# A change to a kernel

A Trainium2 kernel in Tile. Each change is traced through the code before it is run; then its result is given, and at the end why.

## The inputs

From the reference program:

~~~python
D_MODEL = 1024
BATCH = 1
SEQ = 2048
DEPTH = 1
HEAD_DIM = 64
N_HEADS = 8
N_KV_HEADS = 2
GROUP = N_HEADS // N_KV_HEADS
WINDOW = 128
BLOCK = 128
ATTN_SCALE = HEAD_DIM ** -0.5
ATTN_WIDTH = N_HEADS * HEAD_DIM
KV_WIDTH = N_KV_HEADS * HEAD_DIM
CONV_GROUPS = 8
CONV_WIDTH = CONV_GROUPS * 64
CONV_K = 3
IN_WIDTH = ATTN_WIDTH + 2 * KV_WIDTH + 3 * CONV_WIDTH + 2 * D_MODEL
D_FF = 2816
FFN_CONV_K = 3
NORM_EPS = 1e-5
kernel_name = "hybrid_swa_sink_shortconv_gated_convffn"
_drawn_inputs = setup_inputs
def setup_inputs(seed: int = 0) -> dict:
    key = jax.random.key(seed)
    ks = jax.random.split(key, 16)
    f32 = jnp.float32
    def nrm(k, shape, scale):
        return jax.random.normal(k, shape, f32) * scale
    return {
        "x": nrm(ks[0], (BATCH, SEQ, D_MODEL), 1.0),
        "mix_norm": 1.0 + nrm(ks[1], (DEPTH, D_MODEL), 0.02),
        "w_in": nrm(ks[2], (DEPTH, D_MODEL, IN_WIDTH), D_MODEL ** -0.5),
        "b_in": nrm(ks[3], (DEPTH, IN_WIDTH), 0.02),
        "sinks": nrm(ks[4], (DEPTH, N_HEADS), 0.5),
        "conv_w": nrm(ks[5], (DEPTH, CONV_K, CONV_WIDTH), CONV_K ** -0.5),
        "w_attn_branch": nrm(ks[6], (DEPTH, ATTN_WIDTH, D_MODEL), ATTN_WIDTH ** -0.5),
        "w_conv_branch": nrm(ks[7], (DEPTH, CONV_WIDTH, D_MODEL), CONV_WIDTH ** -0.5),
        "w_out": nrm(ks[8], (DEPTH, D_MODEL, D_MODEL), D_MODEL ** -0.5),
        "ffn_norm": 1.0 + nrm(ks[9], (DEPTH, D_MODEL), 0.02),
        "w_up": nrm(ks[10], (DEPTH, D_MODEL, 2 * D_FF), D_MODEL ** -0.5),
        "ffn_conv_w": nrm(ks[11], (DEPTH, FFN_CONV_K, 2 * D_FF), FFN_CONV_K ** -0.5),
        "w_down": nrm(ks[12], (DEPTH, D_FF, D_MODEL), D_FF ** -0.5),
        "final_norm": 1.0 + nrm(ks[13], (D_MODEL,), 0.02),
    }
def setup_inputs(seed=0):
    import zlib
    import numpy as np
    out = dict(_drawn_inputs(seed))
    spreads = {}
    factors = {'mix_norm': 2.742, 'sinks': 64.0, 'ffn_norm': 12.036, 'final_norm': 7.532, 'b_in': 3.412}
    for name, (base, spread) in spreads.items():
        noise = np.random.default_rng([zlib.crc32(name.encode()), seed]).standard_normal(out[name].shape)
        drawn = base * np.exp(spread * noise) if base else spread * noise
        out[name] = __import__('jax').numpy.asarray(drawn.astype(out[name].dtype))
    for name, factor in factors.items():
        out[name] = (out[name] * factor).astype(out[name].dtype)
    return out
~~~

## The kernel

This version passes the check below. Parts that the changes do not touch are left out, as marked.

~~~python
from contextlib import ExitStack
import concourse.bass as bass
import concourse.tile as tile
from concourse import mybir
from concourse._compat import with_exitstack
from concourse.masks import make_identity
F32 = mybir.dt.float32
F32R = mybir.dt.float32r
ALU = mybir.AluOpType
AF = mybir.ActivationFunctionType
AX = mybir.AxisListType
P = 128
S = 2048
D = 1024
T = 512
NCH = S // T
NT = T // P
KD = D // P
NH, HD, G = 8, 64, 4
DFF = 2816
NF = DFF // P
EPS = 1e-5
# ... lines 23 to 102 stand in the diff
    def tick():
        for e in list(later):
            e[0] -= 1
            if e[0] < 0:
                later.remove(e)
                e[1]()
    def weights(c, i):
        tick()
# ... lines 111 to 119 stand in the diff
        nc.tensor.matmul(ps, al, bh, start=False, stop=stop)
# ... lines 121 to 132 stand in the diff
            return ps
        t = tmp(f"r{name}")
        nc.vector.tensor_tensor(out=t, in0=ps, in1=rb, op=ALU.mult)
        return t
    def split(dh, dl, src):
        nc.scalar.copy(out=dh, in_=src)
        nc.vector.tensor_sub(out=dl, in0=src, in1=dh.bitcast(F32))
    def split_bias(dh, dl, src, b):
        nc.scalar.activation(out=dh, in_=src, func=AF.Identity, bias=b)
        nc.vector.scalar_tensor_tensor(out=dl, in0=src, scalar=b, in1=dh.bitcast(F32), op0=ALU.add, op1=ALU.subtract)
    def split_scale(dh, dl, src, g):
        nc.scalar.activation(out=dh, in_=src, func=AF.Copy, scale=g)
        nc.vector.scalar_tensor_tensor(out=dl, in0=src, scalar=g, in1=dh.bitcast(F32), op0=ALU.mult, op1=ALU.subtract)
    def square_sum(acc, src, k):
        if k == 0:
            nc.scalar.activation(out=acc, in_=src, func=AF.Square)
            return
# ... lines 150 to 157 stand in the diff
        parts = [acc, *more]
        for t in range(n):
            for i, a in enumerate(parts):
                nc.tensor.matmul(ps[:, t:t + 1], a[:, t * P:(t + 1) * P], ones, start=i == 0, stop=i == len(parts) - 1)
        ms = p_s.tile([P, NT], F32, name=f"ms{name}", tag="ms")
        r = p_s.tile([P, NT], F32, name=f"r{name}", tag="r")
        nc.vector.tensor_scalar(out=ms[:, :n], in0=ps[:, :n], scalar1=1.0 / D, scalar2=EPS, op0=ALU.mult, op1=ALU.add)
        nc.gpsimd.tensor_tensor(out=r[:, :n], in0=ms[:, :n], in1=nhalf[:, :n], op=ALU.pow)
        return r[:, :n]
    def rstd_row(r, name, copy=True):
        pb = psum(f"rb{name}")
        n = r.shape[-1]
        for t in range(n):
# ... lines 171 to 205 stand in the diff
        return st, xT
    def mixer_inputs(c, xT, st):
        if c:
            nc.scalar.copy(out=kT[:, :, 0:P], in_=kT[:, :, T:T + P].bitcast(F32))
            nc.scalar.copy(out=vt[:, 0, :, :], in_=vt[:, NT, :, :].bitcast(F32))
        q = p_16.tile([P, 2, 4, T], F32R, name=f"q{c}", tag="t16")
        vT = tmp(f"vT{c}")
        rb = None
        def take_k(ps):
            for kv in range(2):
                r = ROWS[kv]
                split_bias(kT[r, kv, P:], kT[r, 2 + kv, P:], ps[r, :], bc[r, I_K:I_K + 1])
                nc.scalar.copy(out=kT[ROWS[1 - kv], kv, P:], in_=kT[r, kv, P:].bitcast(F32))
        def take_v(ps):
            nc.scalar.activation(out=vT, in_=ps, func=AF.Identity, bias=bc[:, I_V:I_V + 1])
        def take_q(j, ps):
            for kv in range(2):
# ... lines 223 to 233 stand in the diff
            p0 = project(c, I_Q, xT, "q0_0")
            r = rstd_tokens(acc, "a0")
            p1 = project(c, I_Q + 1, xT, "q0_1")
            rb = rstd_row(r, "a0")
            take_k(scaled(pk, rb, "k0"))
            take_v(scaled(pv, rb, "v0"))
            take_q(0, scaled(p0, rb, "q0_0"))
            take_q(1, scaled(p1, rb, "q0_1"))
        else:
            take_k(project(c, I_K, xT, f"k{c}"))
            take_v(project(c, I_V, xT, f"v{c}"))
            for j in range(2):
                take_q(j, project(c, I_Q + j, xT, f"q{c}_{j}"))
        take_q(2, project(c, I_Q + 2, xT, f"q{c}_2", rb))
        pv = psum(f"vp{c}")
        for t in range(NT):
            nc.tensor.transpose(pv[:, t * P:(t + 1) * P], vT[:, t * P:(t + 1) * P], ident)
        split(vt[:, 1:, 0::3, :], vt[:, 1:, 1:3, :], pv.rearrange("p (t k d) -> p t k d", t=NT, k=2))
        take_q(3, project(c, I_Q + 3, xT, f"q{c}_3", rb))
        return q, rb
    def scores(c, q, b):
# ... lines 255 to 261 stand in the diff
            for kv in range(2):
                ps = psum(f"sc{c}_{b}_{hp}_{kv}").rearrange("p (h n) -> p h n", h=2)
                for h in range(2):
                    nc.tensor.matmul(ps[:, h, k0:], q[:, kv, hp * 2 + h, qs], kT[:, kv, keys], start=True, stop=False)
                    nc.tensor.matmul(ps[:, h, k0:], q[:, kv, hp * 2 + h, qs], kT[:, 2 + kv, keys], start=False, stop=True)
                nc.vector.scalar_tensor_tensor(out=ss[kv][:, hp * 2:hp * 2 + 2, k0:256], in0=ps[:, :, k0:],
                                               scalar=SCALE, in1=mask[:, None, k0:].to_broadcast([P, 2, 256 - k0]),
                                               op0=ALU.mult, op1=ALU.add)
        for kv in range(2):
            s = ss[kv]
            nm = f"{c}_{b}_{kv}"
            m = p_s.tile([P, G], F32, name=f"m{nm}", tag="m")
            den = p_s.tile([P, G], F32, name=f"den{nm}", tag="den")
            rden = p_s.tile([P, G], F32, name=f"rden{nm}", tag="rden")
            nc.vector.tensor_reduce(out=m, in_=s[:, :, k0:], axis=AX.X, op=ALU.max, negate=True)
            for g in range(G):
                nc.scalar.activation(out=s[:, g, k0:], in_=s[:, g, k0:], func=AF.Exp, bias=m[:, g:g + 1],
                                     accum_out=den[:, g:g + 1])
            nc.vector.reciprocal(out=rden, in_=den)
            nc.vector.tensor_tensor(out=s[:, :, k0:256], in0=s[:, :, k0:256],
                                    in1=rden[:, :, None].to_broadcast([P, G, 256 - k0]), op=ALU.mult)
        return ss
    def weights_to_keys(c, b, ss):
        pts = {}
        for kv in range(2):
            for kb in range(1 if c == 0 and b == 0 else 0, 2):
# ... lines 288 to 294 stand in the diff
    def attend(c, b, pts, attn):
        o = tmp(f"o{c}_{b}")
        for kv in range(2):
            po = psum(f"po{c}_{b}_{kv}")
            mms = [(vt[:, b + kb, 2 * kv:2 * kv + 2, :].rearrange("p a d -> p (a d)"), pt[:, i, :])
                   for (kv_, kb), pt in pts.items() if kv_ == kv for i in range(2)]
            for n, (v, p) in enumerate(mms):
                nc.tensor.matmul(po, v, p, start=n == 0, stop=n == len(mms) - 1)
            mine, other = ROWS[kv], ROWS[1 - kv]
            nc.scalar.copy(out=o[mine, :], in_=po[other, :])
            nc.vector.tensor_tensor(out=o[mine, :], in0=po[mine, :], in1=o[mine, :], op=ALU.add)
        bs = slice(b * P, (b + 1) * P)
        split(attn[:, 0, :, bs], attn[:, 1, :, bs], o.rearrange("p (g t) -> p g t", g=G))
    def conv_tiles(c, xT, rb, conv):
        for ct in range(4):
            ps = project(c, I_CC + ct, xT, f"cc{c}_{ct}", rb)
            cc = tmp(f"ccs{c}_{ct}")
            nc.scalar.activation(out=cc, in_=ps, func=AF.Identity, bias=bc[:, I_CC + ct:I_CC + ct + 1])
            yield
            ps = project(c, I_CX + ct, xT, f"cx{c}_{ct}", rb)
            u = tmp(f"u{c}_{ct}", T + 2)
            if c:
                nc.scalar.copy(out=u[:, 0:2], in_=uh[:, ct, :])
            else:
                nc.gpsimd.memset(u[:, 0:2], 0.0)
            nc.vector.scalar_tensor_tensor(out=u[:, 2:], in0=ps, scalar=bc[:, I_CX + ct:I_CX + ct + 1], in1=cc,
# ... lines 321 to 329 left out
            nc.vector.scalar_tensor_tensor(out=y, in0=ps, scalar=bc[:, I_CB + ct:I_CB + ct + 1], in1=y, op0=ALU.add,
                                           op1=ALU.mult)
            split(conv[:, 0, ct, :], conv[:, 1, ct, :], y)
            yield
    def gate(c, i, xT, rb):
        ps = project(c, i, xT, f"g{c}_{i}", rb)
        t = tmp(f"sg{c}_{i}")
        nc.scalar.activation(out=t, in_=ps, func=AF.Sigmoid, bias=bc[:, i:i + 1])
        return t
    def mixer(c, xT, st):
        q, rb = mixer_inputs(c, xT, st)
        attn = p_16.tile([P, 2, 4, T], F32R, name=f"attn{c}", tag="t16")
        conv = p_16.tile([P, 2, 4, T], F32R, name=f"conv{c}", tag="t16")
        fill = conv_tiles(c, xT, rb, conv)
        next(fill)
        ss = scores(c, q, 0)
        for _ in range(3):
            next(fill)
        for b in range(1, NT):
            nxt = scores(c, q, b)
            pts = weights_to_keys(c, b - 1, ss)
            next(fill)
            attend(c, b - 1, pts, attn)
            for _ in range(2 if b < NT - 1 else 1):
                next(fill)
            ss = nxt
        sa = gate(c, I_GA, xT, rb)
# ... lines 357 to 365 stand in the diff
            nsa = gate(c, I_GA + j + 1, xT, rb) if j < 7 else None
            product(pa, wt, range(4), pairs(attn, 4))
# ... lines 368 to 516 stand in the diff
            w_down, final_norm):
    import numpy as np
    f = {k: np.asarray(v) for k, v in locals().items() if k != "np"}
    def heads(a):
        return a.reshape((2, G, HD) + a.shape[1:]).swapaxes(0, 1).reshape(a.shape)
    def cols(a):
        return a.reshape(KD, P, -1, P).transpose(2, 1, 0, 3).reshape(-1, P, 1024)
    def down(g):
        a = f["w_down"][0][GROUPS[g][0] * P:(GROUPS[g][-1] + 1) * P]
        n = FG[g]
        return a.reshape(n, P, n, 8 // n, P).transpose(2, 1, 3, 0, 4).reshape(n, P, 1024)
    w_in0 = f["w_in"][0]
    w_in0 = np.concatenate([heads(w_in0[:, :512].T).T, w_in0[:, 512:]], axis=1)
    b_in0 = np.concatenate([heads(f["b_in"][0][:512]), f["b_in"][0][512:]])
    branch = np.concatenate([heads(f["w_attn_branch"][0]), f["w_conv_branch"][0]], axis=0)
    w = np.concatenate([cols(w_in0), cols(branch), cols(f["w_out"][0]), cols(f["w_up"][0])]
                       + [down(g) for g in range(len(FG))])
    return {
        "x": f["x"][0].reshape(NCH, T, KD, P).transpose(0, 2, 3, 1),
        "w": w,
        "bcol": b_in0.reshape(34, P).T,
        "g1": f["mix_norm"][0].reshape(KD, P).T,
        "g2": f["ffn_norm"][0].reshape(KD, P).T,
        "gf": f["final_norm"].reshape(KD, P).T,
        "cw": f["conv_w"][0].reshape(3, 4, P).transpose(2, 1, 0).reshape(P, 12),
        "fcw": f["ffn_conv_w"][0].reshape(3, 2 * NF, P).transpose(2, 1, 0).reshape(P, 6 * NF),
        "sinks": f["sinks"].reshape(1, NH),
    }
def kernel(**inputs):
# ... lines 546 to 553 left out
    for name in _INS:
        a = _np.ascontiguousarray(laid[name])
        arrays[f"in_{name}_dram"] = a
        args.append(nc.dram_tensor(f"in_{name}_dram", a.shape, _mybir.dt.from_np(a.dtype), kind="ExternalInput").ap())
    for i, (shape, dtype) in enumerate(_OUTS):
        dt = _mybir.dt.from_np(_np.dtype(dtype))
        args.append(nc.dram_tensor(f"out_{i}_dram", shape, dt, kind="ExternalOutput").ap())
# ... lines 561 to 564 left out
~~~

## The check

Each version is built for the chip and then run in the instruction-level simulator with its race detector on. The run must end, and the outputs must be finite and agree with the reference within bounds. A version can fail by a data race, a semaphore race, a deadlock, NaN or inf, wrong values, a read of memory that it has not written, or a refusal by the build. The simulator fills memory that was never written with NaN and refuses most reads of bytes that still belong to an earlier tile. Tile gives a tile its slot at its first write; tiles of one tag take their slots in the order in which the code first writes them, while other ready work may be reordered; a deadlock over slots is found when the kernel is built.

## Change 1, to the kernel above

~~~diff
--- before.py
+++ after.py
@@ -23,80 +23,102 @@
 SCALE = HD ** -0.5
 NEG = -1e30
 ROWS = [slice(0, HD), slice(HD, 2 * HD)]
-FG = [2, 4, 4, 4, 4, 4]
+FG = [4, 4, 4, 4, 4, 2]
 W_IN, W_BR, W_OUT, W_UP, W_DN = 0, 34, 42, 50, 94
 I_Q, I_K, I_V, I_CB, I_CC, I_CX, I_GA, I_GC = 0, 4, 5, 6, 10, 14, 18, 26
 GROUPS = [list(range(sum(FG[:i]), sum(FG[:i + 1]))) for i in range(len(FG))]
 def _dn_tiles(g):
     n = FG[g]
     return [W_DN + GROUPS[g][0] + i for i in range(n)], 8 // n
-def _ffn_steps():
-    steps = [("up", 0, f) for f in GROUPS[0]]
-    for g in range(len(GROUPS)):
-        nxt = GROUPS[g + 1] if g + 1 < len(GROUPS) else []
-        if nxt:
-            steps.append(("up", g + 1, nxt[0]))
-        steps.append(("down", g, None))
-        steps += [("up", g + 1, f) for f in nxt[1:]]
-    return steps
-FFN_STEPS = _ffn_steps()
-def _chunk_order():
+def _mixer_order():
     o = [I_K, I_V] + [I_Q + j for j in range(4)]
     for ct in range(4):
         o += [I_CC + ct, I_CX + ct, I_CB + ct]
     for j in range(8):
         o += [I_GA + j, I_GC + j, W_BR + j]
-    o += [W_OUT + i for i in range(8)]
-    for kind, g, f in FFN_STEPS:
-        o += [W_UP + f, W_UP + NF + f] if kind == "up" else _dn_tiles(g)[0]
+    return o + [W_OUT + i for i in range(8)]
+def _ffn_order():
+    o = []
+    for f in range(NF):
+        o.append(("A", f))
+        if f:
+            o.append(("S4", f - 1))
+        o += [("S21", f), ("S3", f)]
+    o.append(("S4", NF - 1))
+    for g in range(len(GROUPS)):
+        o += _dn_tiles(g)[0]
     return o
 @with_exitstack
 def layer_kernel(ctx: ExitStack, tc: tile.TileContext, x, w, bcol, g1, g2, gf, cw, fcw, sinks, out):
     nc = tc.nc
     const = ctx.enter_context(tc.tile_pool(name="const", bufs=1))
-    p_x = ctx.enter_context(tc.tile_pool(name="xT", bufs=1))
-    p_16 = ctx.enter_context(tc.tile_pool(name="t16", bufs=4))
-    p_wr = ctx.enter_context(tc.tile_pool(name="wr", bufs=2))
+    p_16 = ctx.enter_context(tc.tile_pool(name="t16", bufs=6))
     p_wh = ctx.enter_context(tc.tile_pool(name="wh", bufs=4))
-    p_4 = ctx.enter_context(tc.tile_pool(name="b4", bufs=8))
-    p_t = ctx.enter_context(tc.tile_pool(name="tmp", bufs=7))
-    p_r = ctx.enter_context(tc.tile_pool(name="rows", bufs=1))
     p_s = ctx.enter_context(tc.tile_pool(name="small", bufs=4))
     p_ps = ctx.enter_context(tc.tile_pool(name="ps", bufs=8, space=bass.MemoryType.PSUM))
+    p_d = ctx.enter_context(tc.tile_pool(name="dram", bufs=1, space=bass.MemoryType.DRAM))
+    pool = {}
     def psum(name):
         return p_ps.tile([P, 512], F32, name=name, tag="ps")
     def tmp(name, n=512):
-        return p_t.tile([P, n], F32, name=name, tag="tmp")
-    def load_stage(c):
-        st = p_16.tile([P, KD, T], F32, name=f"xst{c}", tag="t16")
-        for k in range(KD):
-            nc.sync.dma_start(out=st[:, k, :], in_=x[c, k])
-        return st
+        what = "tmp" if "tmp" in pool else "e"
+        return pool[what].tile([P, n], F32, name=name, tag=what)
+    def dram(name, shape, dt=F32):
+        return p_d.tile(shape, dt, name=name, tag=name)
     def load_const(ap, shape, name):
         t = const.tile(shape, F32, name=name)
         nc.sync.dma_start(out=t, in_=ap)
         return t
-    kT = const.tile([P, 4, P + T], F32R, name="kT")
-    vt = const.tile([P, NT + 1, 4, HD], F32R, name="vt")
-    uh = const.tile([P, 4, 2], F32, name="uh")
-    fh = const.tile([P, 2 * NF, 2], F32, name="fh")
-    fe = const.tile([P, 2 * NF, 2], F32, name="fe")
-    nc.gpsimd.memset(uh, 0.0)
-    nc.gpsimd.memset(kT[:, 2:, :].bitcast(F32), 0.0)
-    order = [(c, i) for c in range(NCH) for i in _chunk_order()]
+    h_d = [[dram(f"hd{c}_{k}", [P, T]) for k in range(KD)] for c in range(NCH)]
+    hn_d = [[dram(f"hnd{c}_{k}", [P, T]) for k in range(KD)] for c in range(NCH)]
+    up_d = [[dram(f"upd{d}_{i}", [P, 2, 4, T]) for i in range(7)] for d in range(2)]
+    act_d = [[[dram(f"actd{d}_{n}_{g}", [P, 2, FG[g], T]) for g in range(len(FG))] for n in range(2)]
+             for d in range(2)]
+    order = [(c, i) for c in range(NCH) for i in _mixer_order()] + [(NCH + d, i) for d in range(2) for i in _ffn_order()]
     ready = {}
+    pairs_raw = {}
     state = {"next": 0, "use": 0}
-    LOOK = 2
+    def raw_tile(name):
+        return pool["wr"].tile([P, 1024], F32, name=name, tag="wr")
     def fetch(parts=1):
         n = state["next"]
         state["next"] = n + 1
-        raw = p_wr.tile([P, 1024], F32, name=f"wr{n}", tag="wr")
         ready[n] = t = p_wh.tile([P, 2, 1024], F32R, name=f"wh{n}", tag="wh")
-        for i in range(parts):
-            cut = slice(i * 1024 // parts, (i + 1) * 1024 // parts)
-            nc.sync.dma_start(out=raw[:, cut], in_=w[order[n][1], :, cut])
+        where, i = order[n]
+        if isinstance(i, tuple):
+            yield fetch_sums(t, where, *i)
+            return
+        raw = raw_tile(f"wr{n}")
+        for p in range(parts):
+            cut = slice(p * 1024 // parts, (p + 1) * 1024 // parts)
+            nc.sync.dma_start(out=raw[:, cut], in_=w[i, :, cut])
             split(t[:, 0, cut], t[:, 1, cut], raw[:, cut])
             yield
+    def fetch_sums(t, where, kind, f):
+        lo, hi = slice(0, 512), slice(512, 1024)
+        nm = f"{where}_{f}"
+        if kind == "A":
+            r1, r2 = raw_tile(f"wra{nm}"), raw_tile(f"wrb{nm}")
+            pairs_raw[where, f] = [r1, r2]
+            nc.sync.dma_start(out=r1, in_=w[W_UP + f])
+            nc.sync.dma_start(out=r2, in_=w[W_UP + NF + f])
+            split(t[:, 0, :], t[:, 1, :], r1)
+        elif kind == "S21":
+            r1, r2 = pairs_raw[where, f]
+            s = raw_tile(f"ws{nm}")
+            pairs_raw[where, f].append(s)
+            nc.vector.tensor_tensor(out=s[:, hi], in0=r2[:, lo], in1=r2[:, hi], op=ALU.add)
+            nc.vector.tensor_tensor(out=s[:, lo], in0=s[:, hi], in1=r1[:, lo], op=ALU.add)
+            split(t[:, 0, :], t[:, 1, :], s)
+        elif kind == "S3":
+            r1, r2, s = pairs_raw[where, f]
+            s3 = pool["e"].tile([P, 512], F32, name=f"ws3{nm}", tag="e")
+            nc.vector.tensor_tensor(out=s3, in0=r1[:, lo], in1=r2[:, lo], op=ALU.add)
+            split(t[:, 0, lo], t[:, 1, lo], s3)
+            nc.vector.tensor_tensor(out=r2[:, lo], in0=s[:, lo], in1=r1[:, hi], op=ALU.add)
+        else:
+            r2 = pairs_raw.pop((where, f))[1]
+            split(t[:, 0, :], t[:, 1, :], r2)
     later = []
     def after(n, step):
         later.append([n, step])
@@ -111,9 +133,14 @@
         n = state["use"]
         assert order[n] == (c, i), (order[n], c, i)
         state["use"] = n + 1
-        while state["next"] <= min(n + LOOK, len(order) - 1):
+        look = 2 if c < NCH - 1 or (c == NCH - 1 and n + 3 < NCH * len(_mixer_order())) else 3
+        while state["next"] <= min(n + look, len(order) - 1):
+            if order[state["next"]][0] >= NCH and "e" not in pool:
+                break
             list(fetch())
-        return ready.pop(n).rearrange("p s (k n) -> p s k n", k=KD)
+        return ready.pop(n)
+    def wtile(c, i):
+        return weights(c, i).rearrange("p s (k n) -> p s k n", k=KD)
     def mm3(ps, ah, al, bh, bl, start, stop):
         nc.tensor.matmul(ps, ah, bh, start=start, stop=False)
         nc.tensor.matmul(ps, ah, bl, start=False, stop=False)
@@ -121,12 +148,12 @@
     def product(ps, wt, ws, srcs):
         for n, (wi, src) in enumerate(zip(ws, srcs)):
             mm3(ps, wt[:, 0, wi, :], wt[:, 1, wi, :], src[0], src[1], n == 0, n == len(srcs) - 1)
-    def pairs(t, n):
+    def pairs(t, n=4):
         return [(t[:, 0, k, :], t[:, 1, k, :]) for k in range(n)]
     def project(c, i, xT, name, rb=None):
-        wt = weights(c, i)
+        wt = wtile(c, i)
         ps = psum(name)
-        product(ps, wt, range(KD), pairs(xT, KD))
+        product(ps, wt, range(KD), [x for t in xT for x in pairs(t)])
         return scaled(ps, rb, name)
     def scaled(ps, rb, name):
         if rb is None:
@@ -150,8 +177,12 @@
         sq = tmp("sq")[:, :src.shape[-1]]
         nc.scalar.activation(out=sq, in_=src, func=AF.Square)
         nc.vector.tensor_tensor(out=acc, in0=acc, in1=sq, op=ALU.add)
+    def row_tile(name, tag, bufs=1):
+        if "rows" in pool:
+            return pool["rows"].tile([P, T], F32, name=name, tag=tag, bufs=bufs)
+        return pool["u"].tile([P, 2 * T + 2], F32, name=name, tag="u")[:, :T]
     def new_acc(name):
-        return p_r.tile([P, T], F32, name=name, tag="acc")
+        return row_tile(name, "acc")
     def rstd_tokens(acc, name, more=()):
         ps = psum(f"ss{name}")
         n = acc.shape[-1] // P
@@ -171,35 +202,42 @@
             nc.tensor.transpose(pb[:, t * P:(t + 1) * P], r[:, t:t + 1].to_broadcast([P, P]), ident)
         if not copy:
             return pb[:, :n * P]
-        rb = p_r.tile([P, T], F32, name=f"rbs{name}", tag="rb", bufs=2)
+        rb = row_tile(f"rbs{name}", "rb", 2)
         nc.scalar.copy(out=rb[:, :n * P], in_=pb[:, :n * P])
         return rb[:, :n * P]
     def rstd_later(acc, name, use, n=1):
         after(n, lambda: (lambda r: after(1, lambda: use(rstd_row(r, name))))(rstd_tokens(acc, name)))
-    def norm1_scale(c, st):
+    def norm1_sums(c):
         acc = new_acc(f"acca{c}")
         for k in range(KD):
-            square_sum(acc, st[:, k, :], k)
-        def scale(rb):
-            for k in range(KD):
-                nc.vector.scalar_tensor_tensor(out=st[:, k, :], in0=st[:, k, :], scalar=g1c[:, k:k + 1], in1=rb,
-                                               op0=ALU.mult, op1=ALU.mult)
-        rstd_later(acc, f"a{c}", scale)
-    def norm1_split(c, st):
-        xT = p_x.tile([P, 2, KD, T], F32R, name=f"xnT{c}", tag="xT")
+            t = tmp(f"xs{c}_{k}")
+            nc.sync.dma_start(out=t, in_=x[c, k])
+            square_sum(acc, t, k)
+            yield
+        rows = {}
+        rstd_later(acc, f"a{c}", lambda rb: rows.update(rb=rb))
+        yield rows
+    def norm1_split(c, rows):
+        xT = x_tiles(c)
         for k in range(KD):
-            split(xT[:, 0, k, :], xT[:, 1, k, :], st[:, k, :])
-        return xT
+            t = tmp(f"xn{c}_{k}")
+            nc.sync.dma_start(out=t, in_=x[c, k])
+            nc.vector.scalar_tensor_tensor(out=t, in0=t, scalar=g1c[:, k:k + 1], in1=rows["rb"], op0=ALU.mult,
+                                           op1=ALU.mult)
+            split(xT[k // 4][:, 0, k % 4, :], xT[k // 4][:, 1, k % 4, :], t)
+            yield xT
+    def x_tiles(c):
+        return [p_16.tile([P, 2, 4, T], F32R, name=f"xnT{c}_{i}", tag="t16") for i in range(2)]
     def first_loads():
         st = p_16.tile([P, KD, T], F32, name="xst0", tag="t16")
-        xT = p_x.tile([P, 2, KD, T], F32R, name="xnT0", tag="xT")
+        xT = x_tiles(0)
         fetches = [fetch(4), fetch(4)]
         for k in range(KD):
             if k % 2 == 0:
                 for f in fetches:
                     next(f)
             nc.sync.dma_start(out=st[:, k, :], in_=x[0, k])
-            split_scale(xT[:, 0, k, :], xT[:, 1, k, :], st[:, k, :], g1c[:, k:k + 1])
+            split_scale(xT[k // 4][:, 0, k % 4, :], xT[k // 4][:, 1, k % 4, :], st[:, k, :], g1c[:, k:k + 1])
         for f in fetches:
             list(f)
         list(fetch())
@@ -223,11 +261,11 @@
                 r = ROWS[kv]
                 split_bias(q[r, kv, j, :], q[ROWS[1 - kv], kv, j, :], ps[r, :], bc[r, I_Q + j:I_Q + j + 1])
         if c == 0:
-            wk, wv = weights(c, I_K), weights(c, I_V)
+            wk, wv = wtile(c, I_K), wtile(c, I_V)
             pk, pv = psum("k0"), psum("v0")
             for k in range(KD):
                 for wt, ps in ((wk, pk), (wv, pv)):
-                    mm3(ps, wt[:, 0, k, :], wt[:, 1, k, :], xT[:, 0, k, :], xT[:, 1, k, :], k == 0, k == KD - 1)
+                    mm3(ps, wt[:, 0, k, :], wt[:, 1, k, :], *pairs(xT[k // 4])[k % 4], k == 0, k == KD - 1)
             acc = new_acc("acca0")
             for k in range(KD):
                 square_sum(acc, st[:, k, :], k)
@@ -255,7 +293,7 @@
         k0 = P if c == 0 and b == 0 else 0
         keys = slice(b * P + k0, b * P + 256)
         qs = slice(b * P, (b + 1) * P)
-        ss = [p_4.tile([P, G, 257], F32, name=f"s{c}_{b}_{kv}", tag="b4") for kv in range(2)]
+        ss = [pool["b4"].tile([P, G, 257], F32, name=f"s{c}_{b}_{kv}", tag="b4") for kv in range(2)]
         for kv in range(2):
             nc.scalar.copy(out=ss[kv][:, :, 256], in_=sinkb[:, kv * G:(kv + 1) * G])
         for hp in range(2):
@@ -288,7 +326,7 @@
                 ps = psum(f"pt{c}_{b}_{kv}_{kb}")
                 for g in range(G):
                     nc.tensor.transpose(ps[:, g * P:(g + 1) * P], ss[kv][:, g, kb * P:(kb + 1) * P], ident)
-                pt = p_4.tile([P, 2, T], F32R, name=f"pts{c}_{b}_{kv}_{kb}", tag="b4")
+                pt = pool["b4"].tile([P, 2, T], F32R, name=f"pts{c}_{b}_{kv}_{kb}", tag="b4")
                 split(pt[:, 0, :], pt[:, 1, :], ps)
                 pts[kv, kb] = pt
         return pts
@@ -357,9 +395,11 @@
         pts = weights_to_keys(c, NT - 1, ss)
         sc = gate(c, I_GC, xT, rb)
         attend(c, NT - 1, pts, attn)
+        filler = fillers(c)
         merged = [p_16.tile([P, 2, 4, T], F32R, name=f"mg{c}_{i}", tag="t16") for i in range(2)]
         for j in range(8):
-            wt = weights(c, W_BR + j)
+            wt = wtile(c, W_BR + j)
+            next(filler, None)
             pc, pa = psum(f"brc{c}_{j}"), psum(f"bra{c}_{j}")
             product(pc, wt, range(4, 8), pairs(conv, 4))
             nc.vector.tensor_tensor(out=sc, in0=pc, in1=sc, op=ALU.mult)
@@ -368,149 +408,265 @@
             nc.vector.tensor_tensor(out=sa, in0=pa, in1=sa, op=ALU.mult)
             nc.vector.tensor_tensor(out=sa, in0=sa, in1=sc, op=ALU.add)
             split(merged[j // 4][:, 0, j % 4, :], merged[j // 4][:, 1, j % 4, :], sa)
+            next(filler, None)
             if j < 7:
                 sa, sc = nsa, gate(c, I_GC + j + 1, xT, rb)
         return merged
+    def fillers(c):
+        sums = norm1_sums(c + 1) if c + 1 < NCH else iter(())
+        ups = up_operands(0, (c - 2) * 2, (c - 1) * 2) if c >= 2 else iter(())
+        for i in range(16):
+            if i < 9:
+                rows = next(sums, None)
+                if rows is not None:
+                    next_rows[c + 1] = rows
+            next(ups, None)
+            yield
+        for _ in ups:
+            pass
     def load_h(c):
         hs = []
         for k in range(0, KD, 2):
-            t = p_4.tile([P, 2, T], F32, name=f"h{c}_{k}", tag="b4")
+            t = pool["b4"].tile([P, 2, T], F32, name=f"h{c}_{k}", tag="b4")
             for i in range(2):
                 nc.sync.dma_start(out=t[:, i, :], in_=x[c, k + i])
                 hs.append(t[:, i, :])
         return hs
     def out_proj(c, merged, hs):
-        hT = p_x.tile([P, 2, KD, T], F32R, name=f"hnT{c}", tag="xT")
         acc = new_acc(f"accb{c}")
+        fill = norm1_split(c + 1, next_rows.pop(c + 1)) if c + 1 < NCH else iter(())
+        xT = None
         for j in range(KD):
-            wt = weights(c, W_OUT + j)
+            wt = wtile(c, W_OUT + j)
             ps = psum(f"wo{c}_{j}")
-            product(ps, wt, range(KD), pairs(merged[0], 4) + pairs(merged[1], 4))
+            product(ps, wt, range(KD), pairs(merged[0]) + pairs(merged[1]))
             nc.vector.tensor_tensor(out=hs[j], in0=ps, in1=hs[j], op=ALU.add)
-            split_scale(hT[:, 0, j, :], hT[:, 1, j, :], hs[j], g2c[:, j:j + 1])
+            nc.sync.dma_start(out=h_d[c][j], in_=hs[j])
             square_sum(acc, hs[j], j)
-        return hT, acc
-    def ffn_edges():
-        w3 = fcwc.rearrange("p (f k) -> p f k", k=3)
-        t = p_s.tile([P, 2 * NF], F32, name="fet", tag="fet", bufs=1)
-        nc.vector.tensor_tensor(out=fe[:, :, 0], in0=fh[:, :, 1], in1=w3[:, :, 1], op=ALU.mult)
-        nc.vector.tensor_tensor(out=t, in0=fh[:, :, 0], in1=w3[:, :, 0], op=ALU.mult)
-        nc.vector.tensor_tensor(out=fe[:, :, 0], in0=fe[:, :, 0], in1=t, op=ALU.add)
-        nc.vector.tensor_tensor(out=fe[:, :, 1], in0=fh[:, :, 1], in1=w3[:, :, 0], op=ALU.mult)
-    def ffn_tap(c, ft, u):
-        w3 = [fcwc[:, ft * 3 + k:ft * 3 + k + 1] for k in range(3)]
-        a = tmp(f"a{c}_{ft}")
-        nc.scalar.activation(out=a, in_=u, func=AF.Copy, scale=w3[2])
-        nc.scalar.copy(out=fh[:, ft, :], in_=u[:, T - 2:])
-        nc.vector.scalar_tensor_tensor(out=a[:, 1:], in0=u[:, :T - 1], scalar=w3[1], in1=a[:, 1:], op0=ALU.mult,
-                                       op1=ALU.add)
-        nc.vector.scalar_tensor_tensor(out=a[:, 2:], in0=u[:, :T - 2], scalar=w3[0], in1=a[:, 2:], op0=ALU.mult,
-                                       op1=ALU.add)
-        if c:
-            nc.vector.tensor_tensor(out=a[:, 0:2], in0=a[:, 0:2], in1=fe[:, ft, :], op=ALU.add)
-        return a
-    def ffn(c, hT, acc, hs):
-        if c:
-            ffn_edges()
-        acts, st, xT, rb, facc = {}, None, None, None, None
+            xT = next(fill, None)
+        def norm2(rb):
+            for k in range(KD):
+                nc.vector.scalar_tensor_tensor(out=hs[k], in0=hs[k], scalar=g2c[:, k:k + 1], in1=rb, op0=ALU.mult,
+                                               op1=ALU.mult)
+                nc.sync.dma_start(out=hn_d[c][k], in_=hs[k])
+        if c + 1 < NCH:
+            rstd_later(acc, f"b{c}", norm2)
+        else:
+            norm2(rstd_row(rstd_tokens(acc, f"b{c}"), f"b{c}"))
+        return xT
+    def up_operands(d, first, last):
+        big = "b4" if "b4" in pool else "u"
+        def get(name, tag, dt=F32):
+            return pool[tag].tile([P, 2, T], dt, name=f"{name}{d}_{k}", tag=tag)
+        def out(src, places):
+            n = len(places)
+            hi, lo = (get(f"uo{s}{places[0]}_", big if big == "b4" else "a", F32R)[:, :n, :] for s in "hl")
+            split(hi, lo, src)
+            for i, place in enumerate(places):
+                nc.sync.dma_start(out=up_d[d][place][:, 0, k, :], in_=hi[:, i, :].bitcast(F32))
+                nc.sync.dma_start(out=up_d[d][place][:, 1, k, :], in_=lo[:, i, :].bitcast(F32))
+        for k in range(first, last):
+            b1, b2 = get("ub1_", big), get("ub2_", big)
+            for t, i, n, kk in ((b1, 0, 0, k), (b1, 1, 1, k + 4), (b2, 0, 1, k), (b2, 1, 0, k + 4)):
+                nc.sync.dma_start(out=t[:, i, :], in_=hn_d[2 * d + n][kk])
+            yield
+            t13 = get("ut_", big)
+            nc.vector.tensor_tensor(out=t13, in0=b1, in1=b2[:, 0:1, :].to_broadcast([P, 2, T]), op=ALU.subtract)
+            out(b2[:, 1:2, :], [1])
+            yield
+            nc.vector.scalar_tensor_tensor(out=b2[:, 0, :], in0=b1[:, 1, :], scalar=-1.0, in1=t13[:, 0, :], op0=ALU.mult,
+                                           op1=ALU.subtract)
+            nc.vector.scalar_tensor_tensor(out=b2[:, 1, :], in0=b2[:, 0, :], scalar=-1.0, in1=b2[:, 1, :], op0=ALU.mult,
+                                           op1=ALU.subtract)
+            out(b1, [0, 5])
+            yield
+            out(t13, [3, 4])
+            yield
+            out(b2, [2, 6])
+            yield
+    def load_up(d):
+        ts = []
+        for i in range(7):
+            p = p_16 if i < 6 else pool["x7"]
+            t = p.tile([P, 2, 4, T], F32R, name=f"upx{d}_{i}", tag="t16" if i < 6 else "x7")
+            nc.sync.dma_start(out=t.bitcast(F32), in_=up_d[d][i])
+            ts.append(t)
+        return ts
+    def up(d):
+        c = NCH + d
+        xs = load_up(d)
+        n1, n2 = slice(2, T + 2), slice(T + 2, 2 * T + 2)
+        def mms(bank, wt, half, xi, start, stop):
+            ws = wt[:, :, half * 512:(half + 1) * 512].rearrange("p s (k n) -> p s k n", k=4)
+            for k in range(4):
+                ah, al = ws[:, 0, k, :], ws[:, 1, k, :]
+                bh, bl = xs[xi][:, 0, k, :], xs[xi][:, 1, k, :]
+                nc.tensor.matmul(bank, ah, bh, start=start and k == 0, stop=False, skip_group_check=True)
+                nc.tensor.matmul(bank, ah, bl, start=False, stop=False, skip_group_check=True)
+                nc.tensor.matmul(bank, al, bh, start=False, stop=stop and k == 3, skip_group_check=True)
+        def new_u(f, what):
+            ft = f + (NF if what == "v" else 0)
+            u = pool["u"].tile([P, 2 * T + 2], F32, name=f"u{what}{d}_{f}", tag="u")
+            if d == 0:
+                nc.gpsimd.memset(u[:, 0:2], 0.0)
+            else:
+                nc.scalar.copy(out=u[:, 0:2], in_=fh[:, ft, :])
+            return u
+        def taps(u, f, what):
+            ft = f + (NF if what == "v" else 0)
+            if d == 0:
+                nc.scalar.copy(out=fh[:, ft, :], in_=u[:, 2 * T:])
+            a = pool["a"].tile([P, 2 * T], F32, name=f"a{what}{d}_{f}", tag="a")
+            w3 = [fcwc[:, ft * 3 + k:ft * 3 + k + 1] for k in range(3)]
+            nc.scalar.activation(out=a, in_=u[:, 2:], func=AF.Copy, scale=w3[2])
+            for k in (1, 0):
+                nc.vector.scalar_tensor_tensor(out=a, in0=u[:, k:k + 2 * T], scalar=w3[k], in1=a, op0=ALU.mult,
+                                               op1=ALU.add)
+            return a
+        def finish(p, s4):
+            f = p["f"]
+            mms(p["z"], s4, 0, 5, False, True)
+            nc.vector.tensor_tensor(out=p["g"][:, n2], in0=p["z"], in1=p["g"][:, n2], op=ALU.add)
+            mms(p["x"], s4, 1, 6, False, True)
+            nc.scalar.copy(out=p["v"][:, n1], in_=p["x"])
+            ag = taps(p["g"], f, "g")
+            nc.scalar.activation(out=ag, in_=ag, func=AF.Silu)
+            av = taps(p["v"], f, "v")
+            nc.vector.tensor_tensor(out=av, in0=ag, in1=av, op=ALU.mult)
+            g = next(i for i, fs in enumerate(GROUPS) if f in fs)
+            i = f - GROUPS[g][0]
+            for n in range(2):
+                hi, lo = (pool["e"].tile([P, T], F32R, name=f"ac{s}{d}_{f}_{n}", tag="e") for s in "hl")
+                split(hi, lo, av[:, n * T:(n + 1) * T])
+                nc.sync.dma_start(out=act_d[d][n][g][:, 0, i, :], in_=hi.bitcast(F32))
+                nc.sync.dma_start(out=act_d[d][n][g][:, 1, i, :], in_=lo.bitcast(F32))
+        prev = None
+        for f in range(NF):
+            x_, y_, z_ = (psum(f"up{b}{d}_{f}") for b in "xyz")
+            p = {"f": f, "x": x_, "z": z_, "g": new_u(f, "g")}
+            wt = weights(c, ("A", f))
+            mms(x_, wt, 0, 0, True, False)
+            nc.scalar.copy(out=p["g"][:, n1], in_=x_)
+            mms(y_, wt, 1, 1, True, True)
+            nc.vector.tensor_tensor(out=p["g"][:, n1], in0=y_, in1=p["g"][:, n1], op=ALU.add)
+            if prev:
+                finish(prev, weights(c, ("S4", f - 1)))
+            wt = weights(c, ("S21", f))
+            mms(x_, wt, 0, 2, False, False)
+            nc.scalar.copy(out=p["g"][:, n2], in_=x_)
+            mms(z_, wt, 1, 3, True, False)
+            p["v"] = new_u(f, "v")
+            mms(x_, weights(c, ("S3", f)), 0, 4, False, False)
+            nc.scalar.copy(out=p["v"][:, n2], in_=x_)
+            nc.vector.tensor_tensor(out=p["v"][:, n2], in0=z_, in1=p["v"][:, n2], op=ALU.add)
+            prev = p
+        finish(prev, weights(c, ("S4", NF - 1)))
+    def down(d):
+        c = NCH + d
+        hs = []
+        for n in range(2):
+            t = p_16.tile([P, KD, T], F32, name=f"hr{d}_{n}", tag="t16")
+            for k in range(KD):
+                nc.sync.dma_start(out=t[:, k, :], in_=h_d[2 * d + n][k])
+            hs.append([t[:, k, :] for k in range(KD)])
+        fill = up_operands(1, 0, 4) if d == 0 else iter(())
+        def load_act(g):
+            ts = []
+            for n in range(2):
+                t = p_16.tile([P, 2, FG[g], T], F32R, name=f"act{d}_{n}_{g}", tag="t16")
+                nc.sync.dma_start(out=t.bitcast(F32), in_=act_d[d][n][g])
+                ts.append(t)
+            return ts
+        def one(g, acts, wt, per, j, n, accs):
+            k = FG[g]
+            ps = psum(f"dn{d}_{g}_{j}_{n}")
+            product(ps, wt, range(j % per * k, (j % per + 1) * k), pairs(acts[n], k))
+            nc.vector.tensor_tensor(out=hs[n][j], in0=ps, in1=hs[n][j], op=ALU.add)
+            if accs:
+                square_sum(accs[n], hs[n][j], j)
         last = len(GROUPS) - 1
-        for kind, g, f in FFN_STEPS:
-            if kind == "up":
-                if f == GROUPS[g][0]:
-                    if g == last and c + 1 < NCH:
-                        st = load_stage(c + 1)
-                    acts[g] = p_16.tile([P, 2, 4, T], F32R, name=f"act{c}_{g}", tag="t16")
-                if g == last and f == GROUPS[g][1] and c + 1 < NCH:
-                    norm1_scale(c + 1, st)
-                i = f - GROUPS[g][0]
-                pg = project(c, W_UP + f, hT, f"up{c}_{f}")
-                r = rstd_tokens(acc, f"b{c}") if rb is None else None
-                pu = project(c, W_UP + NF + f, hT, f"up{c}_{NF + f}")
-                if rb is None:
-                    rb = rstd_row(r, f"b{c}")
-                ga = ffn_tap(c, f, scaled(pg, rb, f"ug{c}_{f}"))
-                nc.scalar.activation(out=ga, in_=ga, func=AF.Silu)
-                va = ffn_tap(c, NF + f, scaled(pu, rb, f"uv{c}_{f}"))
-                nc.vector.tensor_tensor(out=va, in0=ga, in1=va, op=ALU.mult)
-                split(acts[g][:, 0, i, :], acts[g][:, 1, i, :], va)
+        nxt = load_act(0)
+        for g in range(len(GROUPS)):
+            acts = nxt
+            if g < last:
+                nxt = load_act(g + 1)
+            tiles, per = _dn_tiles(g)
+            if g < last:
+                for ti, i in enumerate(tiles):
+                    wt = wtile(c, i)
+                    for j in range(ti * per, (ti + 1) * per):
+                        for n in range(2):
+                            one(g, acts, wt, per, j, n, None)
+                    next(fill, None)
                 continue
-            act, n = acts.pop(g), FG[g]
-            tiles, per = _dn_tiles(g)
-            if g == last and c == NCH - 1:
-                down_last(c, act, [weights(c, wi) for wi in tiles], per, hs)
-                continue
-            if g == last:
-                xT = norm1_split(c + 1, st)
-                facc = new_acc(f"accf{c}")
-            srcs = pairs(act, n)
-            at_once = 2 if g == last else 1
-            for t0 in range(0, len(tiles), at_once):
-                outs = []
-                for ti in range(t0, t0 + at_once):
-                    wt = weights(c, tiles[ti])
-                    outs += [(ti * per + jj, jj, wt, psum(f"dn{c}_{g}_{ti * per + jj}")) for jj in range(per)]
-                for ks in ((range(n - 1), (n - 1,)) if g == last else (range(n),)):
-                    for j, jj, wt, ps in outs:
-                        for k in ks:
-                            mm3(ps, wt[:, 0, jj * n + k, :], wt[:, 1, jj * n + k, :], *srcs[k], k == 0, k == n - 1)
-                for j, jj, wt, ps in outs:
-                    nc.vector.tensor_tensor(out=hs[j], in0=ps, in1=hs[j], op=ALU.add)
-                    if g == last:
-                        square_sum(facc, hs[j], j)
-        if facc is not None:
-            rstd_later(facc, f"f{c}", lambda rb: store(c, hs, rb, slice(0, T)), 2)
-        return xT
-    def down_last(c, act, wts, per, hs):
-        n, H = 8 // per, T // 2
-        for half in range(2):
-            ts = slice(half * H, (half + 1) * H)
-            acc = new_acc(f"accf{c}_{half}")[:, :H]
-            for j in range(KD):
-                tick()
-                ps = psum(f"dl{half}_{j}")[:, :H]
-                product(ps, wts[j // per], range(j % per * n, (j % per + 1) * n), [(a[:, ts], e[:, ts]) for a, e in
-                                                                               pairs(act, n)])
-                nc.vector.tensor_tensor(out=hs[j][:, ts], in0=ps, in1=hs[j][:, ts], op=ALU.add)
-                if j < KD - 1 or half == 0:
-                    square_sum(acc, hs[j][:, ts], j)
-            if half == 0:
-                rstd_later(acc, f"f{c}_0", lambda rb, ts=ts: store(c, hs, rb, ts))
-        sq = tmp("sq")[:, :H]
-        nc.scalar.activation(out=sq, in_=hs[-1][:, ts], func=AF.Square)
-        store(c, hs, rstd_row(rstd_tokens(acc, f"f{c}_1", [sq]), f"f{c}_1", copy=False), ts)
+            for _ in fill:
+                pass
+            accs = [new_acc(f"accf{d}_{n}") for n in range(2)]
+            wts = [wtile(c, i) for i in tiles]
+            for n in range(2):
+                for j in range(KD):
+                    if n:
+                        tick()
+                    one(g, acts, wts[j // per], per, j, n, accs)
+                if n == 0:
+                    rstd_later(accs[0], f"f{d}_0", lambda rb: store(2 * d, hs[0], rb, slice(0, T)))
+            if d == 0:
+                rstd_later(accs[1], f"f{d}_1", lambda rb: store(2 * d + 1, hs[1], rb, slice(0, T)))
+            else:
+                store(2 * d + 1, hs[1], rstd_row(rstd_tokens(accs[1], f"f{d}_1"), f"f{d}_1", copy=False), slice(0, T))
     def store(c, hs, rb, ts):
         for k in range(KD):
-            o = tmp(f"out{c}_{k}")[:, :ts.stop - ts.start]
+            o = pool["e"].tile([P, T], F32, name=f"out{c}_{k}", tag="e")
             nc.vector.scalar_tensor_tensor(out=o, in0=hs[k][:, ts], scalar=gfc[:, k:k + 1], in1=rb, op0=ALU.mult,
                                            op1=ALU.mult)
             nc.sync.dma_start(out=out[c, k, :, ts], in_=o)
+    next_rows = {}
+    fh = const.tile([P, 2 * NF, 2], F32, name="fh")
     g1c = load_const(g1, [P, KD], "g1c")
-    stage, xT = first_loads()
-    bc = load_const(bcol, [P, 34], "bc")
-    g2c = load_const(g2, [P, KD], "g2c")
-    gfc = load_const(gf, [P, KD], "gfc")
-    cwc = load_const(cw, [P, 12], "cwc")
-    fcwc = load_const(fcw, [P, 3 * 2 * NF], "fcwc")
-    sinkb = load_const(sinks.to_broadcast([P, NH]), [P, NH], "sinkb")
-    ident = const.tile([P, P], F32, name="ident")
-    make_identity(nc, ident)
-    ones = const.tile([P, 1], F32, name="ones")
-    nc.gpsimd.memset(ones, 1.0)
-    nhalf = const.tile([P, NT], F32, name="nhalf")
-    nc.gpsimd.memset(nhalf, -0.5)
-    mask = const.tile([P, 256], F32, name="mask")
-    nc.gpsimd.memset(mask, 0.0)
-    nc.gpsimd.affine_select(out=mask, in_=mask, pattern=[[-1, 256]], compare_op=ALU.is_ge, fill=NEG, base=128,
-                            channel_multiplier=1)
-    nc.gpsimd.affine_select(out=mask, in_=mask, pattern=[[1, 256]], compare_op=ALU.is_gt, fill=NEG, base=0,
-                            channel_multiplier=-1)
-    for c in range(NCH):
-        merged = mixer(c, xT, stage)
-        hs = load_h(c)
-        hT, acc = out_proj(c, merged, hs)
-        xT = ffn(c, hT, acc, hs)
-    while later:
-        tick()
+    with ExitStack() as mix:
+        def mpool(name, bufs):
+            return mix.enter_context(tc.tile_pool(name=name, bufs=bufs))
+        cm = mpool("cm", 1)
+        pool.update(wr=mpool("wr", 2), b4=mpool("b4", 8), tmp=mpool("tmp", 7), rows=mpool("rows", 1))
+        kT = cm.tile([P, 4, P + T], F32R, name="kT")
+        vt = cm.tile([P, NT + 1, 4, HD], F32R, name="vt")
+        uh = cm.tile([P, 4, 2], F32, name="uh")
+        nc.gpsimd.memset(uh, 0.0)
+        nc.gpsimd.memset(kT[:, 2:, :].bitcast(F32), 0.0)
+        stage, xT = first_loads()
+        bc = load_const(bcol, [P, 34], "bc")
+        g2c = load_const(g2, [P, KD], "g2c")
+        gfc = load_const(gf, [P, KD], "gfc")
+        cwc = load_const(cw, [P, 12], "cwc")
+        fcwc = load_const(fcw, [P, 3 * 2 * NF], "fcwc")
+        sinkb = load_const(sinks.to_broadcast([P, NH]), [P, NH], "sinkb")
+        nc.scalar.activation(out=fcwc[:, 3 * NF:], in_=fcwc[:, 3 * NF:], func=AF.Copy, scale=-1.0)
+        ident = const.tile([P, P], F32, name="ident")
+        make_identity(nc, ident)
+        ones = const.tile([P, 1], F32, name="ones")
+        nc.gpsimd.memset(ones, 1.0)
+        nhalf = const.tile([P, NT], F32, name="nhalf")
+        nc.gpsimd.memset(nhalf, -0.5)
+        mask = cm.tile([P, 256], F32, name="mask")
+        nc.gpsimd.memset(mask, 0.0)
+        nc.gpsimd.affine_select(out=mask, in_=mask, pattern=[[-1, 256]], compare_op=ALU.is_ge, fill=NEG, base=128,
+                                channel_multiplier=1)
+        nc.gpsimd.affine_select(out=mask, in_=mask, pattern=[[1, 256]], compare_op=ALU.is_gt, fill=NEG, base=0,
+                                channel_multiplier=-1)
+        for c in range(NCH):
+            merged = mixer(c, xT, stage)
+            hs = load_h(c)
+            xT = out_proj(c, merged, hs)
+        pool.clear()
+    with ExitStack() as ffn:
+        def fpool(name, bufs):
+            return ffn.enter_context(tc.tile_pool(name=name, bufs=bufs, reuse_waits="tile"))
+        pool.update(x7=fpool("x7", 1), wr=fpool("wrf", 4), e=fpool("e", 4), u=fpool("u", 3), a=fpool("a", 2))
+        for d in range(2):
+            up(d)
+            down(d)
+        while later:
+            tick()
 _INS = ["x", "w", "bcol", "g1", "g2", "gf", "cw", "fcw", "sinks"]
 _OUTS = [((NCH, KD, P, T), "float32")]
 def _layout(x, mix_norm, w_in, b_in, sinks, conv_w, w_attn_branch, w_conv_branch, w_out, ffn_norm, w_up, ffn_conv_w,
~~~

### Trace

1. The diff, hunk by hunk.
 - Constants: `FG` becomes `[4, 4, 4, 4, 4, 2]`. The weight order splits into `_mixer_order` (four chunks) and `_ffn_order` (two passes `d`).
 - Pools: tag `t16` grows from 4 to 6 slots, `p_x` goes, and `wr`, `b4`, `tmp` and `rows` move into a mixer-only stack. DRAM tiles `h_d`, `hn_d`, `up_d` and `act_d` are added.
 - Weights: `fetch_sums` builds sums of weight blocks in tags `wr` and `e`, and `look` rises to 3 for the late part.
 - Rows: `row_tile` falls back to tag `u` when `rows` is absent.
 - Norm 1: x is loaded twice and spread over the fillers; `xT` is now two `t16` tiles.
 - Scores and weights take `pool["b4"]`; the mixer pulls `fillers`.
 - Out projection and FFN: `norm2` writes `hn_d`, and `up_operands`, `load_up`, `up` and `down` are new. `store` uses tag `e`.
 - Set-up: value taps are negated in `fcwc`; the FFN pools are `x7` 1, `wr` 4, `e` 4, `u` 3, `a` 2.

2. Arithmetic of the seven products. Write r1 = [A11, A12] and r2 = -[A21, A22]; B11 and B21 are chunk n=0's k halves, B12 and B22 those of n=1.
 `up_operands`: `t13` = [B11-B12, B22-B12]. `b2[:,0]` = -B22-(B11-B12) = -T2. `b2[:,1]` = T2-B21 = T4. Place 1 is split from B21 before it is overwritten.
 Weights: `s[hi]` = r2lo+r2hi = -S1, `s[lo]` = -S2, `s3` = r1lo+r2lo = S3, and `r2[lo]` = -S2+A12 = S4.
 Products: x takes M1, M6 and M7, then -A22·T4; y takes M2; z takes M5, then M3. So g n1 = M1+M2, g n2 = U2+M5+M3, v n2 = U3+M5 and v n1 = U3-M4. The v rows come out negated, and `scale=-1.0` on `fcwc[:, 3 * NF:]` cancels that. The halo `fh` carries the same sign. Values agree.

3. Is a PSUM partial sum lost? Only x's M1, y's M2 and z's M5 carry start=True, each once in its own bank. The later `start=False` matmuls add where bits are set. The reads between are synchronised reads of a partial sum, which the Trainium skill's PSUM page says the hardware allows. VectorE takes one PSUM input in each add. Closed.

4. Space in the mixer phase, bytes per partition, rounded to 32: t16 98304, wh 32768, wr 8192, b4 8×4128=33024, tmp 7×2080=14560, rows 6144, cm 10240+5120+32+1024=16416, const about 1824, small about 640. The sum is 211872 against about 208 KiB. It fits by about 1 KiB. The FFN phase: 133536 + x7 16384 + wr 16384 + e 8192 + u 12384 + a 8192 = 195072. Fits.

5. Weight ring. `wh` has 4 slots; at use n, tile n+3 needs the slot of n-1, whose matmuls are already traced. `wr` in the FFN has 4: r1_0, r2_0, s_0, r1_1, then r2_1 and s_1 take the slots of r1_0 and s_0, both free after `S3` of f=0, which precedes `A` of f=1. It advances the same way in the middle and at the end.

6. Tag `u` with 3 slots inside `down(0)`. `up_operands(1, 0, 4)` holds b1, b2 and t13, and is drained by `for _ in fill` before `accs`. Then accf0_0, accf0_1 and rb of `f0_0` are first written in that order. `rstd_later` with n=1 fires `rstd_tokens` on the second tick and `rstd_row` plus the store on the fourth. The n=1 loop has eight ticks, so chunk 0's store is traced by j=3. accf0_0 and that rb are then released.

7. What remains at the end of `down(0)`: `rstd_later(accs[1], f"f{d}_1", ...)` only queues chunk 1's norm. So accf0_1 and `hs[1]` (the whole tile hr0_1, tag `t16`) stay live into `up(1)`, and the ticks come from `weights`.
 - `load_up(1)` first writes upx1_0 to upx1_5 in `t16`: six tiles, and six slots in all.
 - f=0: `new_u` g0 takes one `u` slot, written by the `fh` copy. `weights(A,0)` is tick 1.
 - `weights(S21,0)` is tick 2: `rstd_tokens`, after which accf0_1 is free.
 - `new_u` v0 takes the second slot. `weights(S3,0)` is tick 3.
 - f=1: the dict calls `new_u(f, "g")`, so g1 takes the third slot.
 - `weights(A,1)` is tick 4: `rstd_row` asks `row_tile`, hence tag `u`, for a fourth tile rb1, then `store` reads `hs[1]`.

8. Can rb1 get a slot? g0, v0 and g1 hold all three. g0 is released only after `taps(p["g"])` in `finish(0)`, traced later; scheduling other ready work first would permit that, were its inputs ready. `finish(0)` needs `mms(p["z"], s4, 0, 5, ...)`, so upx1_5 must be loaded.
 upx1_5 is the sixth `t16` tile. The older tiles hold hr0_0, hr0_1, two of act group 4 and two of group 5. All but hr0_1 are released without rb1. Tiles of a tag are first written in code order, so upx1_5 cannot be written until all six slots are available, hr0_1's included.
 hr0_1 is released by chunk 1's store, which reads rb1.

9. Is there a way out through v0? Its sums use operands 0, 2, 3, 4 and 6, not 5. But `taps(v0)` first writes tag `a` after `taps(g0)` does, and `ag` reads g0's n2 half, which needs operand 5. So v0 is held too. g1 is released only by `finish(1)`, later still, and needs the same operands. No exit exists: rb1 waits for g0 or v0, these for upx1_5, that for hr0_1's store, and that for rb1.

10. Remaining places. In `up(0)` nothing is left in `later` that matters: the last chunk calls `norm2(rstd_row(...))` directly. In the last pass the final store is direct with `copy=False`, so it asks no `u` slot for that row. `up_operands(0, ...)` at c=2 and 3 reads `hn_d[0]` and `hn_d[1]`, written by `norm2` of chunks 0 and 1.

11. Weighing. Arithmetic, PSUM flags, weight rings and space close. The slot cycle between tags `u` and `t16` at the start of pass 1 does not depend on a schedule, since first-write order and slot counts fix it. The builder should find it as a deadlock. Any doubt rests on how slots are handed out, and the stated order leaves little.

Verdict before the run: it deadlocks (chance of passing: 6 in 100).

### Result

The version deadlocked.

~~~text
DeadlockException: Deadlock detected!
Tile rbsf0_1_14360 (needed by I-14361, InstTensorCopy from kernel.py::206) is waiting for a slot of tag 'u' of pool 'u' (bufs=3); all of that tag's slots are held by ug1_0_14256, ug1_1_14353, uv1_0_14328.
Tile upx1_5_14249 (needed by I-14250, InstDMACopy from kernel.py::492) is waiting for a slot of tag 't16' of pool 't16' (bufs=6); all of that tag's slots are held by hr0_1_12598, upx1_0_14239, upx1_1_14241, upx1_2_14243, upx1_3_14245, upx1_4_14247.
Tile wrb5_2_14420 (needed by I-14422, InstDMACopy from kernel.py::104) is waiting for a slot of tag 'wr' of pool 'wrf' (bufs=4); all of that tag's slots are held by wra5_1_14259, wra5_2_14419, wrb5_1_14260, ws5_1_14331.
If the tiles on a line above must be live at the same time, raise bufs= for their tag or give some of them another tag.
  line 717, in kernel: with _tile.TileContext(nc) as tc:
~~~

## Trying a fix

Steps 7 to 9 found this: `rbsf0_1` is the fourth `u` tile behind `ug1_0`, `uv1_0` and `ug1_1`; `upx1_5` waits for `hr0_1`, freed by that row's store. `wrb5_2` waits downstream. The repair stores chunk 1 inside `down(0)`, without a copied row.

~~~diff
--- before.py
+++ after.py
@@ -611,8 +611,5 @@
                 if n == 0:
                     rstd_later(accs[0], f"f{d}_0", lambda rb: store(2 * d, hs[0], rb, slice(0, T)))
-            if d == 0:
-                rstd_later(accs[1], f"f{d}_1", lambda rb: store(2 * d + 1, hs[1], rb, slice(0, T)))
-            else:
-                store(2 * d + 1, hs[1], rstd_row(rstd_tokens(accs[1], f"f{d}_1"), f"f{d}_1", copy=False), slice(0, T))
+            store(2 * d + 1, hs[1], rstd_row(rstd_tokens(accs[1], f"f{d}_1"), f"f{d}_1", copy=False), slice(0, T))
     def store(c, hs, rb, ts):
         for k in range(KD):
~~~

Both passes now trace the store before `load_up`, so `hr0_1` and `accf0_1` are released without any `u` slot of the next pass. The row stays in one of eight PSUM banks, and each `store` instruction has that single PSUM input. The four `e` slots still rotate, and no space is added. In tags `u` and `a`, `up(1)` repeats the slot pattern of `up(0)`. The remaining risk is a numerical fault or race that the failed build hid. Chance of passing: 85 in 100.

The patched version passed the check.

The pass confirms that storing chunk 1 inside `down(0)` breaks the cycle. It tests neither the numbers nor ordering on hardware, as the patched version was not run on a chip. The patch cures the fault: this norm and store are traced before `up(1)` instead of among its products, and Tile may still reorder ready work around them. A separate tag for the rows in `row_tile` is another place for a repair. "Both passes now trace the store before `load_up`" holds for pass 0: no `load_up` follows pass 1's store.

## Why change 1 failed

The deciding rule comes from the stated behaviour of Tile: a tag's tiles are first written in code order, and a slot frees only after its holder's last access. Work queued in one phase must therefore not need a slot whose holders wait for that same work. Before the change a separate pool, `p_r`, held these rows, so they never competed with the tiles of the up projection.

On a chip. The build stops while the instructions are being ordered, so no program exists and nothing reaches a chip.

The trace in hindsight. Steps 7 to 9 decided it, and the message bears them out. One step is false. Step 5 says "tile n+3 needs the slot of n-1, whose matmuls are already traced". In the last group of `down`, `wts = [wtile(c, i) for i in tiles]` takes both tiles before any product. With look 3, in `down(0)` the second call fetches S3 of f=0 into the slot of the first, whose matmuls are not yet traced. The patched version keeps look 3 there and passes: those matmuls do not need the waiting tile, and the `e` tile of S3 leaves three slots of that tag for the squares. The result settles step 11's doubt about slot order.

To carry over. When deferred work crosses into the next phase, list every tile it keeps live and the tag of every tile it first writes. Then check whether that tag's holders wait for a slot that the deferred work itself must free.
